# A change to a kernel

A Trainium2 kernel in raw Bass. Each change is traced through the code before it is run; then its result is given, and at the end why.

## The inputs

From the reference program:

~~~python
D_MODEL = 1024
BATCH = 1
SEQ = 256
DEPTH = 1
A_HEADS = 8
A_HEAD_DIM = 64
A_WIDTH = A_HEADS * A_HEAD_DIM
MOBA_BLOCK = 256
MOBA_TOPK = 3
MOBA_Q_CHUNK = 32
B_HEADS = 8
B_NOPE = 64
B_ROPE = 32
B_V = 64
B_WIDTH = B_HEADS * B_V
Q_LORA = 256
KV_LORA = 128
MLA_Q_BLOCK = 128
PEER_HEADS = 8
PEER_NKEYS = 128
PEER_EXPERTS = PEER_NKEYS * PEER_NKEYS
PEER_HALF = 128
PEER_QDIM = 2 * PEER_HALF
PEER_TOPK = 16
PEER_TOKEN_CHUNK = 128
ROPE_THETA = 10000.0
RMS_EPS = 1e-6
IN_WIDTHS = (A_WIDTH, A_WIDTH, A_WIDTH, Q_LORA, KV_LORA, B_ROPE, D_MODEL, D_MODEL)
IN_TOTAL = 3 * A_WIDTH + Q_LORA + KV_LORA + B_ROPE + 2 * D_MODEL
DEPTH_2 = 2
PLE_DIM = 256
N_EVEN = (DEPTH_2 + 1) // 2
N_ODD = DEPTH_2 // 2
A_WIDTH_2 = D_MODEL // 2
A_GROUPS = 4
A_GROUP_DIM = A_WIDTH_2 // A_GROUPS
A_CHUNK = 128
B_HEADS_2 = 4
B_HEAD_DIM = (D_MODEL // 2) // B_HEADS_2
B_WIDTH_2 = B_HEADS_2 * B_HEAD_DIM
B_CONV = 4
B_CHUNK = 64
C_HEADS = 8
C_HEAD_DIM = D_MODEL // (2 * C_HEADS)
Q_BLOCK = 128
def setup_inputs(seed=0):
    out = dict(first_inputs(seed))
    for name, value in second_inputs(seed + 1).items():
        if name != "x":
            out[name + "_2"] = value
    return out
def setup_inputs(seed=0):
    import zlib
    import numpy as np
    out = dict(_drawn_inputs(seed))
    spreads = {}
    factors = {'mix_norm_g': 7.725,
     'q_norm_g': 8.0,
     'kv_norm_g': 8.0,
     'ffn_norm_g': 26.08,
     'gmlp_v_gain_2': 3.643,
     'gdn_a_log_2': 3.092,
     'attn_q_gain_2': 2.991,
     'attn_k_gain_2': 3.301,
     'diff_lambda_2': 5.582,
     'ln_ple_2': 5.002}
    for name, (base, spread) in spreads.items():
        noise = np.random.default_rng([zlib.crc32(name.encode()), seed]).standard_normal(out[name].shape)
        drawn = base * np.exp(spread * noise) if base else spread * noise
        out[name] = __import__('jax').numpy.asarray(drawn.astype(out[name].dtype))
    for name, factor in factors.items():
        out[name] = (out[name] * factor).astype(out[name].dtype)
    return out
~~~

## The kernel

This version passes the check below. Parts that the changes do not touch are left out, as marked.

~~~python
from contextlib import ExitStack
import math
import numpy as np
import concourse.bass as bass
from concourse import mybir
# ... lines 6 to 11 stand in the diff
ALU = mybir.AluOpType
AX_X = mybir.AxisListType.X
P = 128
SEQ, D = 256, 1024
NT = SEQ // P
# ... lines 17 to 22 left out
B_DK = B_NOPE + B_ROPE
Q_LORA, KV_LORA = 256, 128
VC_W = 512 + Q_LORA + KV_LORA + B_ROPE
PE_H, NKEYS, TOPK = 8, 128, 16
G_H, G_DK, G_CH = 4, 128, 64
# ... lines 28 to 33 stand in the diff
LAM_INIT = 0.8 - 0.6 * math.exp(-0.3)
RING = 4
AHEAD = 3
GAINS = ["mix", "ffn", "ln_e", "mlp0", "ple0", "ln_o", "mlp1", "ple1", "final"]
TURNS = ["mix", "ffn", "ffn", "ln_e", "mlp0", "ple0", "ln_o", "mlp1", "ple1"]
# ... lines 39 to 58 left out
def chunk_plan():
# ... lines 60 to 78 left out
    cols("u", "expert_u", range(NKEYS))
    rows("v", "expert_v", range(NKEYS), 0, D)
# ... lines 81 to 105 left out
U0, V0 = FIRST["u"], FIRST["v"]
HALF = NKEYS // 2
QUAD = 4
STEPS = SEQ // QUAD
# ... lines 110 to 167 left out
def program(nc, ins, out):
    ctx = ExitStack()
    with ctx:
        base = -(-nc.sbuf_base // 32) * 32
        def at(name, offset, shape, dtype=F32):
            return nc.alloc_sbuf_tensor_at(name, shape, dtype, offset=base + offset)
        sems = {}
        def sem(name):
            name = SHARED.get(name, (name, 0))[0]
            if name not in sems:
                sems[name] = ctx.enter_context(nc.semaphore(name))
            return sems[name]
        def upto(name, value):
            return value + SHARED.get(name, (name, 0))[1]
        KB = 1024
        BIG, HT, MISC = 48 * KB, 176 * KB, 192 * KB
        w_raw = at("w_raw", 0, [P, RING, 1024])
        w_hi = at("w_hi", 16 * KB, [P, RING, 1024], F32R)
        w_lo = at("w_lo", 32 * KB, [P, RING, 1024], F32R)
        hT = at("hT", HT, [P, 2, KD, SEQ], F32R)
# ... lines 188 to 194 stand in the diff
        ident = small("ident", [P, P])
        iota_row = small("iota_row", [P, P])
# ... lines 197 to 211 stand in the diff
        causal = at("causal", GT_AT, [P, 3 * P])
        causal1 = at("causal1", HOT2 + 2 * KB, [P, 3 * P])
        WST = at("WST", HOT2, [P, M_G, P])
        masks = at("masks", GT_AT, [P, 6, P])
        ones = at("ones", HOT2 + 3 * KB + KB // 2, [P, P])
        dist = at("dist", IS1, [P, 3 * P])
        ss = small("ss", [P, 2, 2])
        ms = small("ms", [P, 2])
        rstd = small("rstd", [P, 2])
        minus_half = small("minus_half", [P, 16])
        gsum = small("gsum", [P, 8])
        gvar = small("gvar", [P, 8])
        kdf = small("kdf", [P, 8])
        eps_warm = small("eps_warm", [P, 2])
        epsc, warm = eps_warm[:, 0:1], eps_warm[:, 1:2]
        rows_f = small("rows_f", [P, N_FREQ])
        pos_i = small("pos_i", [P, 2], I32)
        pos_f = small("pos_f", [P, 2])
        stat = small("stat", [P, 64])
        sq16 = small("sq16", [P, 16])
        sq32 = small("sq32", [P, 32])
        gc = small("gc", [P, 8])
        egc = small("egc", [P, 8])
        gl = small("gl", [P, 16])
        mx1 = small("mx1", [P, 16, 2])
        sum1 = small("sum1", [P, 16, 2])
# ... lines 238 to 240 left out
        def big(name, kb, shape, dtype=F32):
            assert kb * KB + 4 * int(np.prod(shape[1:])) <= 128 * KB, name
            return at(name, BIG + int(kb * KB), shape, dtype)
        X = big("X", 120, [P, NT, D])
# ... lines 245 to 272 left out
        act_e = big("act_e", 0, [P, NKEYS, SEQ])
        QPT = big("QPT", 64, [P, 16, SEQ])
        KST = big("KST", 80, [P, 16, NKEYS])
        SC = big("SC", 88, [P, NT, 16, NKEYS])
# ... lines 277 to 289 left out
        XB = at("XB", HT + 4 * KB, [P, NT, D])
# ... lines 291 to 355 left out
        acc = [ctx.enter_context(nc.psum_tensor(f"acc{i}", [P, 512], F32)) for i in range(4)]
        col = [ctx.enter_context(nc.psum_tensor(f"col{i}", [P, 512], F32)) for i in range(2)]
        mb = [ctx.enter_context(nc.psum_tensor(f"mb{i}", [P, 512], F32)) for i in range(2)]
# ... lines 359 to 370 left out
            n = 8 * GAINS.index(TURNS[turn]) + k
            return cols[:, n:n + 1]
        def have_rstd(eng, which, t=NT - 1):
            eng.wait_ge(sem("rstd"), NT * which + t + 1)
        iota_ps = acc[0][:, 0:P]
        first_ps = acc[0][:, P:P + SEQ]
        index_ps = acc[1]
        is_ps = acc[1]
        gelu_ps = [acc[2], acc[3]]
        sum_ps = [acc[2][:, SEQ:2 * SEQ], acc[3][:, SEQ:2 * SEQ]]
        ba = stat[:, 0:16].rearrange("p (t n) -> p t n", t=NT)
        inv1 = stat[:, 8:40].rearrange("p (w t) -> p w t", t=NT)
        head_r = col[0][:, 0:32]
        head_gain = col[1][:, 0:2 * C_DH]
        sp_x, sp_d, sp_r = stat[:, 40:48], sq32[:, 0:8], sq32[:, 16:24]
# ... lines 386 to 418 left out
        def _(sp):
            sp.dma_start(X[:, 0, :], x_dram[:, 0, :]).then_inc(sem("x0_in"), 16)
# ... lines 421 to 433 left out
            while j < len(PLAN):
# ... lines 435 to 441 left out
                if j == FIRST["query"] + 8:
                    sp.wait_ge(sem("ev_wout"), upto("ev_wout", 4))
                    sp.dma_start(x_spill, X[:, :, :]).then_inc(sem("x_spilled"), 16)
                if j == FIRST["zba"]:
                    used(sp, V0 + 1)
                    sp.wait_ge(sem("x_spilled"), 16)
                    sp.dma_start(XB[:, :, :], x_spill).then_inc(sem("x_back"), 16)
                    sp.wait_ge(sem("gate"), STEPS)
# ... lines 450 to 464 left out
            for b in range(4):
                t, c = b // 2, slice((b % 2) * 512, (b % 2 + 1) * 512)
                sp.wait_ge(sem("x_ple1"), upto("x_ple1", b + 1))
                sp.dma_start(out_dram[:, t, c], X[:, t, c]).then_inc(sem("stored"), 16)
# ... lines 469 to 471 left out
        def _(pe):
# ... lines 473 to 722 left out
            def u_chunk(q, r):
# ... lines 724 to 726 left out
                slot = (U0 + q) % RING
                chunk_in(U0 + q, r)
# ... lines 729 to 732 left out
                    mm(both, wh[:, k, :], hT[:, :, k, :], start=k == 0, stop=k == KD - 1,
                       skip_group_check=True)
                    m = mm(both[:, 0, :], wl[:, k, :], hT_hi[:, k, :], start=False,
                           stop=k == KD - 1, skip_group_check=True)
# ... lines 737 to 747 stand in the diff
                    n = r * 4 + q
                    hi, lo = (W0_hi, W0_lo) if first and q < 2 else (W_hi, W_lo)
                    pe.wait_ge(sem("W_hi"), n + 1)
                    pe.wait_ge(sem("W_lo"), n + 1)
                    row_chunk(V0 + q, r, lambda t: hi[:, q, t * P:(t + 1) * P],
                              lambda t: lo[:, q, t * P:(t + 1) * P],
                              first and q == 0, last and q == 3,
                              second_half=(lambda: pe.wait_ge(sem("u_gated"), STEPS))
# ... lines 756 to 766 left out
            for n in range(LOOPED, HALF):
                if n == HALF - 2:
# ... lines 769 to 776 left out
            for s in range(STEPS):
                gates(s)
                u_chunk(s % 4, (HALF + s) // 4)
            v_round(0, first=True)
            with pe.Fori(1, NKEYS // 4 - 1) as r:
                v_round(r)
            v_round(NKEYS // 4 - 1, last=True)
# ... lines 784 to 794 left out
            def token_major():
# ... lines 796 to 799 left out
                fills("tok", maps[0:4])
# ... lines 801 to 803 left out
                fills("tok", maps[4:6], n0=4)
# ... lines 805 to 1134 left out
        def _(act):
            f = nc.scalar.activation
            counts = {}
            def then(ins, name):
                counts[name] = counts.get(name, 0) + 1
                ins.then_inc(sem(name), 1)
                act.wait_ge(sem(name), upto(name, counts[name]))
            def split(j, i=0):
                s = j % RING
                act.wait_ge(sem(f"raw{s}"), upto(f"raw{s}", (j // RING + 1 + i) * 16))
                if j >= RING:
                    used(act, j - RING, i)
                w = PLAN[j][4] if j < len(PLAN) else D
                f(w_hi[:, s, 0:w], w_raw[:, s, 0:w], ACT.Copy).then_inc(sem(f"hi{s}"), 1)
# ... lines 1149 to 1160 left out
            def turned(turn, dst=hT_hi, first=None):
                for k in range(KD):
                    if k % 2 == 0:
                        act.wait_ge(sem("xnT"), 4 * (turn - (turn > T_EXPERTS)) + k // 2 + 1)
                    f(dst[:, k, :], banks_of(turn)[k // 2][:, (k % 2) * SEQ:(k % 2 + 1) * SEQ],
                      ACT.Copy, scale=gain_of(turn, k)).then_inc(sem("hT_hi"), 1)
                    if first and k == 1:
                        first()
            def evacuate(g, dst, func, ev, which):
                have_rstd(act, which)
                for t in range(NT):
                    for n in range(2):
                        acc_full(act, g, 2 * t + n)
                        o = dst(t, n)
                        f(o, acc[2 * t + n][:, 0:o.shape[1]], func,
                          scale=rstd[:, t:t + 1]).then_inc(sem(ev), 1)
            halves = lambda m: lambda t, n: m[:, t, n * 512:(n + 1) * 512]
            def stream_hi(name, fills=range(4)):
                for b in fills:
                    act.wait_ge(sem(name + "_T"), upto(name + "_T", b + 1))
                    f(hT_hi[:, 2 * b:2 * b + 2, :].rearrange("p k s -> p (k s)"), mb[b % 2][:, :],
                      ACT.Copy).then_inc(sem(name + "_H"), 1)
            act.wait_ge(sem("eps"), 1)
            nc.scalar.dma_start(X[:, 1, :], x_dram[:, 1, :]).then_inc(sem("x1_in"), 16)
# ... lines 1185 to 1203 left out
            f(stat[:, 4:6], stat[:, 0:2], ACT.Sqrt, bias=epsc[:, 0:1], scale=1.0 / Q_LORA).then_inc(
                sem("crms"), 1)
            f(stat[:, 6:8], stat[:, 2:4], ACT.Sqrt, bias=epsc[:, 0:1], scale=1.0 / KV_LORA).then_inc(
                sem("crms"), 1)
            split_to(FIRST["ga"] + 5)
            for b in range(4):
                act.wait_ge(sem("qa_T"), upto("qa_T", b + 1))
                f(QTA[:, 2 * b:2 * b + 2, :].rearrange("p a s -> p (a s)"), mb[b % 2][:, :],
                  ACT.Copy, scale=-A_DH ** -0.5 if b < 2 else 1.0).then_inc(sem("qa_E"), 1)
# ... lines 1213 to 1215 left out
            def copy_probs(u, dst, full, free, n, signal):
# ... lines 1217 to 1219 left out
                f(dst[:, n % 2, :], mb[n % 2][:, 0:3 * P], ACT.Copy).then_inc(sem(signal), 1)
            def gate_b(half):
                for t in range(NT):
# ... lines 1223 to 1226 left out
                    f(GB[:, t, half * 512:(half + 1) * 512], acc[2 + t][:, :], ACT.Copy,
                      scale=rstd[:, t:t + 1]).then_inc(sem("ev_gb"), 1)
            for u in range(A_H + B_H):
# ... lines 1230 to 1232 left out
                f(Pr[:, u % 2, 0:P], Sm[:, u % 2, 0:P], ACT.Exp, bias=mx[:, u, 0:1], scale=-1.0,
                  accum_out=sums[:, u, 0:1]).then_inc(sem("exp0"), 1)
                f(Pr[:, u % 2, P:3 * P], Sm[:, u % 2, P:3 * P], ACT.Exp, bias=mx[:, u, 1:2],
                  scale=-1.0, accum_out=sums[:, u, 1:2]).then_inc(sem("exp"), 1)
                if u == 1:
                    for n in range(2):
                        acc_full(act, "kvup", 2 + n)
                        kv = acc[2 + n][:, :].rearrange("p (h d) -> p h d", h=4)
                        f(KF[:, 1, 4 * n:4 * n + 4, 0:B_NOPE], kv[:, :, 0:B_NOPE], ACT.Copy)
                        f(VB[:, 1, 4 * n:4 * n + 4, :], kv[:, :, B_NOPE:], ACT.Copy).then_inc(
# ... lines 1243 to 1251 left out
                if 12 <= u <= 13:
                    b = u - 12
                    act.wait_ge(sem("yA_T"), b + 1)
                    f(yA_hi[:, 2 * b:2 * b + 2, :].rearrange("p k s -> p (k s)"), mb[(u + 1) % 2][:, :],
                      ACT.Copy).then_inc(sem("yA_H"), 1)
# ... lines 1257 to 1269 left out
            def key_scores(b):
                for t in range(NT):
                    act.wait_ge(sem("scT"), 2 * b + t + 1)
                    f(SC[:, t, 4 * b:4 * b + 4, :].rearrange("p a n -> p (a n)"), mb[t][:, :],
                      ACT.Copy, scale=rstd[:, t:t + 1]).then_inc(sem("sc"), 1)
            for n in range(16):
                if n == 3:
                    for k in range(KD):
                        if k % 2 == 0:
                            act.wait_ge(sem("fullT"), k + 2)
                        f(hT_hi[:, k, :], block_of(T_EXPERTS, k), ACT.Copy).then_inc(
                            sem("hT_hi"), 1)
                split_to(FIRST["query"] + n + 4)
                if n in (6, 9, 13):
                    key_scores((6, 9, 13).index(n))
                used(act, FIRST["query"] + n)
                f(QPT[:, n, :], col[n % 2][:, 0:SEQ], ACT.Copy).then_inc(sem("qp"), 1)
            def u_chunk(q, r):
# ... lines 1288 to 1295 stand in the diff
                    act.wait_ge(sem("u_gated"), s - 1)
                x = f(gelu_ps[s % 2][:, 0:known], sum_ps[s % 2][:, 0:known], ACT.Gelu)
# ... lines 1298 to 1303 stand in the diff
                    key_scores(3)
                u_chunk(q, 0)
            with act.Fori(1, LOOPED // 4 - 1) as r:
                for q in range(4):
                    u_chunk(q, r)
            for n in range(LOOPED - 4, HALF):
# ... lines 1310 to 1315 stand in the diff
            for s in range(STEPS - 1):
                u_chunk_gated(s)
            def first_hi(q):
                f(W0_hi[:, q, :], act_e[:, q, :], ACT.Copy).then_inc(sem("W_hi"), 1)
            act.wait_ge(sem("gated"), STEPS)
            first_hi(0)
            first_hi(1)
            u_chunk_gated(STEPS - 1)
            def gated_hi(r, q):
                c = 4 * r + q % 4 if q < 4 else 4 * (r + 1) + q % 4
                q, n = q % 4, r if q < 4 else r + 1
                if not (isinstance(c, int) and c < 4):
                    used(act, V0 + q, n - 1)
                f(W_hi[:, q, :], act_e[:, c, :], ACT.Copy).then_inc(sem("W_hi"), 1)
            def v_round(r, count=4):
                for q in range(4):
                    split(V0 + q + AHEAD, r)
                    if q < count:
                        gated_hi(r, q + 2)
            act.wait_ge(sem("u_gated"), STEPS)
            v_round(0)
            with act.Fori(1, NKEYS // 4 - 1) as r:
                v_round(r)
            v_round(NKEYS // 4 - 1, count=2)
            done[0] = FIRST["zba"] + AHEAD
# ... lines 1341 to 1347 left out
            for t in range(NT):
                x = f(RD[:, t, :], ident[:, :], ACT.Copy, scale=r12[:, t:t + 1])
# ... lines 1350 to 1353 left out
            for t in range(NT):
                acc_full(act, "zba", 2 * t + 1)
                f(stat[:, 8 * t:8 * t + 8], acc[2 * t + 1][:, 0:8], ACT.Copy,
                  scale=r12[:, t:t + 1]).then_inc(sem("ba"), 1)
# ... lines 1358 to 1363 left out
            for t in range(NT):
                acc_full(act, "zba", 2 * t)
                f(Z[:, t, :], acc[2 * t][:, :], ACT.Silu, scale=r12[:, t:t + 1]).then_inc(
# ... lines 1367 to 1385 left out
            for t in range(NT):
                act.wait_ge(sem("gdiff"), 2 * t + 1)
                f(decA[:, t, :, :], decA[:, t, :, :], ACT.Exp, scale=-1.0).then_inc(sem("dec"), 1)
# ... lines 1389 to 1394 left out
            def times_egc(dst, src, ready, name):
                act.wait_ge(sem(ready), upto(ready, 1))
                for t in range(NT):
                    for h in range(G_H):
                        x = f(dst[:, t, h, :], src[:, t, h, :], ACT.Copy,
                              scale=egc[:, 4 * t + h:4 * t + h + 1])
                x.then_inc(sem(name), 1)
            def odd_maps(ns):
                for n in ns:
                    act.wait_ge(sem("fT_T"), upto("fT_T", n + 1))
                    f(fT[:, n % 4, n // 4, :, :].rearrange("p h d -> p (h d)"), mb[1][:, :],
                      ACT.Copy).then_inc(sem("fT_A"), 1)
# ... lines 1407 to 1413 left out
            for t in range(NT):
                acc_full(act, "uv", 2 * t)
                f(UV[:, t, 0:512], acc[2 * t][:, :], ACT.Gelu_apprx_tanh,
                  scale=r12[:, t:t + 1]).then_inc(sem("ev_uv"), 1)
                acc_full(act, "uv", 2 * t + 1)
                for g in range(M_G):
                    x = f(UV[:, t, 512 + g * P:512 + (g + 1) * P],
                          acc[2 * t + 1][:, g * P:(g + 1) * P], ACT.Gelu_apprx_tanh,
                          scale=r12[:, t:t + 1], accum_out=gsum[:, 4 * t + g:4 * t + g + 1])
# ... lines 1423 to 1435 left out
            for s, (result, _, _, _) in enumerate(SOLVE):
# ... lines 1437 to 1442 left out
                for t in range(NT):
                    if result in PLAIN:
                        n = NT * s + t
                        act.wait_ge(sem("sv"), n + 1)
                        f(plain[result][:, t, :, :].rearrange("p h f -> p (h f)"),
                          solve_banks[n % 6][:, :], ACT.Copy).then_inc(sem("sv_A"), 1)
# ... lines 1449 to 1455 left out
            def delta_hi(t):
                act.wait_ge(sem("oc_T"), upto("oc_T", 3 + t))
                f(hT_hi[:, 4:8, t * P:(t + 1) * P], mb[t][:, :].rearrange("p (k s) -> p k s", k=4),
                  ACT.Copy).then_inc(sem("oc_H"), 1)
# ... lines 1460 to 1507 left out
            def head_squares(g):
                for t in range(NT):
                    for n in range(2):
                        act.wait_ge(sem("raw_" + g), upto("raw_" + g, 2 * t + n + 1))
                        f(SQ[:, t, n * 512:(n + 1) * 512], acc[2 * t + n][:, :], ACT.Square,
                          scale=rstd[:, t:t + 1]).then_inc(sem("ev_" + g), 1)
            for m, nxt in enumerate(("k1", "v1")):
# ... lines 1515 to 1524 left out
                f(sq32[:, :], sq32[:, :], ACT.Sqrt, bias=epsc[:, 0:1], scale=1.0 / C_DH).then_inc(
                    sem("qk_root"), 1)
            for b in range(4):
                act.wait_ge(sem("qm_T"), upto("qm_T", b + 1))
                f(QKT[:, 2 * b:2 * b + 2, :].rearrange("p a s -> p (a s)"), mb[b % 2][:, :],
                  ACT.Copy).then_inc(sem("qm_E"), 1)
# ... lines 1531 to 1540 left out
            def o1_hi(b, bank):
                act.wait_ge(sem("o1_T"), b + 1)
                f(hT_hi[:, 2 * b:2 * b + 2, :].rearrange("p k s -> p (k s)"), bank[:, :],
                  ACT.Copy).then_inc(sem("o1_H"), 1)
            for h in range(C_H):
                for w in (2 * h, 2 * h + 1):
# ... lines 1547 to 1551 left out
                    f(PR1[:, w % 4, P:3 * P], S1[:, w % 2, P:3 * P], ACT.Exp, bias=mx1[:, w, 1:2],
                      scale=-1.0, accum_out=sum1[:, w, 1:2]).then_inc(sem("exp1"), 1)
# ... lines 1554 to 1573 left out
        def _(pool):
            g = nc.gpsimd
            counts = {}
            def then(ins, name):
                counts[name] = counts.get(name, 0) + 1
                ins.then_inc(sem(name), 1)
                pool.wait_ge(sem(name), upto(name, counts[name]))
# ... lines 1581 to 1593 left out
            def rest(j, i=0):
# ... lines 1595 to 1599 left out
                g.tensor_tensor(w_lo[:, s, 0:w], w_raw[:, s, 0:w], w_hi[:, s, 0:w].bitcast(F32),
                                ALU.subtract).then_inc(sem(f"lo{s}"), 1)
            def block_masks():
                pool.wait_ge(sem("gate"), STEPS)
# ... lines 1604 to 1650 left out
            def rotate_key():
# ... lines 1652 to 1661 left out
                g.tensor_tensor(rk[4], rk[0], rk[1], ALU.subtract).then_inc(sem("rope_k"), 1)
                g.tensor_tensor(rk[5], rk[2], rk[3], ALU.add).then_inc(sem("rope_k"), 1)
# ... lines 1664 to 1668 left out
            def rotate_queries():
# ... lines 1670 to 1679 left out
                g.tensor_tensor(x1, rq[0], rq[1], ALU.subtract).then_inc(sem("rope_p"), 1)
                pool.wait_ge(sem("rope_p"), 5)
                g.tensor_tensor(x2, rq[2], rq[3], ALU.add).then_inc(sem("rope_q"), 1)
# ... lines 1683 to 1730 left out
            while j < len(PLAN):
# ... lines 1732 to 1768 left out
                for n in range(4):
                    if j == FIRST["out_o"] + (3, 4, 4, 5)[n]:
                        r = sq16[:, 4 * n:4 * n + 4]
                        pool.wait_ge(sem("o1_ss"), upto("o1_ss", n + 1))
                        then(g.tensor_scalar(r, r, 1.0 / P, EPS, ALU.mult, ALU.add), "pool")
# ... lines 1774 to 1777 left out
                if j in (FIRST["out_e"] + 5, FIRST["out_e"] + 6):
# ... lines 1779 to 1781 left out
                    then(g.tensor_scalar(r, r, EPS, None, ALU.add), "pool")
# ... lines 1783 to 1786 left out
        def _(dve):
            v = nc.vector
            counts = {}
            def then(ins, name="dve"):
                counts[name] = counts.get(name, 0) + 1
                ins.then_inc(sem(name), 1)
                dve.wait_ge(sem(name), upto(name, counts[name]))
# ... lines 1794 to 1796 left out
            def over(ap, shape, axis):
                return ap.unsqueeze(axis).to_broadcast(shape)
            def hi_lo(hi, lo, src, name):
                then(v.tensor_copy(hi, src))
                then(v.tensor_tensor(lo, src, hi.bitcast(F32), ALU.subtract), name)
            def hi_lo_gain(hi, lo, src, gain, name):
                then(v.tensor_scalar(hi, src, gain, None, ALU.mult))
                then(v.scalar_tensor_tensor(out=lo, in0=src, scalar=gain, in1=hi.bitcast(F32),
                                            op0=ALU.mult, op1=ALU.subtract), name)
            def turned(turn, hi=hT_hi, lo=hT_lo, first=None):
                for k in range(KD):
                    if k % 2 == 0:
                        dve.wait_ge(sem("hT_hi"), KD * turn + k + 2)
                    v.scalar_tensor_tensor(
# ... lines 1811 to 1813 left out
                        op0=ALU.mult, op1=ALU.subtract).then_inc(sem("hT"), 1)
                    if first and k == 1:
                        first()
            def stream_T(name, fills=range(4)):
                for b in fills:
                    dve.wait_ge(sem(name + "_H"), upto(name + "_H", b + 1))
                    k = slice(2 * b, 2 * b + 2)
                    v.tensor_tensor(hT_lo[:, k, :].rearrange("p k s -> p (k s)"), mb[b % 2][:, :],
                                    hT_hi[:, k, :].bitcast(F32).rearrange("p k s -> p (k s)"),
                                    ALU.subtract).then_inc(sem(name + "_E"), 1)
# ... lines 1824 to 1828 left out
            def evac(g, dst, which=None):
                if which is not None:
                    have_rstd(dve, which)
                for t, n, a in banks(g):
                    o = dst(t, n)
                    if which is None:
                        i = v.tensor_copy(o, a[:, 0:o.shape[1]])
                    else:
                        i = v.tensor_scalar(o, a[:, 0:o.shape[1]], rstd[:, t:t + 1], None, ALU.mult)
# ... lines 1838 to 1848 stand in the diff
                    x.then_inc(sem("ev_" + g), 1)
            def copies(name, fill_dst):
                for b, dst in enumerate(fill_dst):
                    dve.wait_ge(sem(name + "_T"), upto(name + "_T", b + 1))
                    then(v.tensor_copy(dst, mb[b % 2][0:dst.shape[0], 0:dst.shape[1]]), name + "_E")
            dve.wait_ge(sem("cols_in"), 16)
            def first_lo():
                dve.wait_ge(sem("hi0"), 1)
                v.tensor_tensor(w_lo[:, 0, :], w_raw[:, 0, :], w_hi[:, 0, :].bitcast(F32),
                                ALU.subtract).then_inc(sem("lo0"), 1)
# ... lines 1859 to 1866 left out
            for ph in range(2):
                then(v.tensor_scalar(ang_k[:, :, ph, :], ang[:, :, ph, :], 1 / (2 * math.pi),
                                     0.25 * ph, ALU.mult, ALU.add))
            then(v.tensor_scalar(ang_k[:, :, :, :], ang_k[:, :, :, :], ROUND, None, ALU.add))
            then(v.tensor_scalar(ang_k[:, :, :, :], ang_k[:, :, :, :], ROUND, None, ALU.subtract))
            a_flat = ang[:, :, :, :].rearrange("p t a f -> p (t a f)")
            k_flat = ang_k[:, :, :, :].rearrange("p t a f -> p (t a f)")
            for turn in TURN:
                then(v.scalar_tensor_tensor(out=a_flat, in0=k_flat, scalar=-turn, in1=a_flat,
                                            op0=ALU.mult, op1=ALU.add))
            then(v.tensor_scalar(ang[:, :, 1, :], ang[:, :, 1, :], math.pi / 2, None, ALU.add))
# ... lines 1878 to 1880 left out
            def rotate(dst1, dst2, x1, x2, shape, axis, f0, f1, tmp, name):
                cos, sin = (ang[:, :, ph, f0:f1] if axis is None else
                            over(ang[:, :, ph, f0:f1], shape, axis) for ph in (1, 0))
# ... lines 1884 to 1886 left out
                then(v.tensor_tensor(dst1, tmp[0], tmp[1], ALU.subtract))
                then(v.tensor_tensor(dst2, tmp[2], tmp[3], ALU.add), name)
# ... lines 1889 to 1907 left out
            def masked(dst, src, mask, low, name):
                for t, (a, b) in enumerate(((0, P), (P, 3 * P))):
                    i = v.tensor_tensor_reduce(dst[:, a:b], src[:, a:b], mask[:, a:b], 1.0, -LOWEST,
                                               ALU.add, ALU.min, low[:, t:t + 1])
# ... lines 1912 to 1922 left out
            for u in range(A_H + B_H):
# ... lines 1924 to 1945 left out
                if 14 <= u <= 15:
                    b = u - 14
                    dve.wait_ge(sem("yA_H"), upto("yA_H", b + 1))
                    v.tensor_tensor(
                        yA_lo[:, 2 * b:2 * b + 2, :].rearrange("p k s -> p (k s)"), mb[(u + 1) % 2][:, :],
                        yA_hi[:, 2 * b:2 * b + 2, :].bitcast(F32).rearrange("p k s -> p (k s)"),
                        ALU.subtract).then_inc(sem("yA_E"), 1)
# ... lines 1953 to 1970 left out
            def merge_add(i):
# ... lines 1972 to 1974 left out
                v.tensor_tensor(M[:, t, c], acc[2 * t + n][:, :], M[:, t, c], ALU.add).then_inc(
# ... lines 1976 to 1998 left out
            for k in range(KD):
                if k % 2 == 0:
                    dve.wait_ge(sem("hT_hi"), KD * T_EXPERTS + k + 2)
                v.tensor_tensor(hT_lo[:, k, :], block_of(T_EXPERTS, k),
                                hT_hi[:, k, :].bitcast(F32), ALU.subtract).then_inc(sem("hT"), 1)
            summed = [0]
            def both_halves():
# ... lines 2006 to 2009 left out
                v.tensor_reduce(sum_ps[n % 2], col[n % 2][:, :].rearrange("p (a s) -> p s a", a=2),
                                AX_X, ALU.add).then_inc(sem("u_sum"), 1)
# ... lines 2012 to 2026 left out
            for b in range(4):
                for t in range(NT):
                    dve.wait_ge(sem("sc"), 2 * b + t + 1)
                    for n in range(4 * b, 4 * b + 4):
                        top16(tk_v[:, t, n, :], tk_i[:, t, n, :], SC[:, t, n, :], tk_s2[:, 0:NKEYS])
# ... lines 2032 to 2034 left out
            first = first_ps.rearrange("p (t h a) -> p t h a", t=NT, h=PE_H)
# ... lines 2036 to 2040 left out
            for t in range(NT):
                for h in range(PE_H):
                    then(v.tensor_tensor(tk_c[:, :].rearrange("p (a b) -> p a b", a=TOPK),
                                         over(first[:, t, h, :], [P, TOPK, TOPK], 2),
                                         over(tk_v[:, t, 2 * h + 1, :], [P, TOPK, TOPK], 1),
                                         ALU.add))
# ... lines 2047 to 2055 left out
            for m in range(2):
                for t in range(NT):
                    ix = index[:, t, :, :].rearrange("p (h m) a -> p m h a", m=2)[:, m]
                    e = tk_e[:, :, :, :].rearrange("p h k a -> p (h k) a")
                    then(v.tensor_tensor(
                        e, over(tk_pf[:, m, t, :, :].rearrange("p h k -> p (h k)"),
                                [P, PE_H * TOPK, TOPK], 2),
                        over(iota_ps[:, 0:TOPK], [P, PE_H * TOPK, TOPK], 1), ALU.is_equal))
                    both_halves()
                    then(v.tensor_tensor(tk_e[:, :, :, :], tk_e[:, :, :, :],
                                         over(ix, [P, PE_H, TOPK, TOPK], 2), ALU.mult))
                    both_halves()
                    then(v.tensor_reduce(tk_sel[:, m, t, :, :].rearrange("p h k -> p (h k)"), e,
                                         AX_X, ALU.add))
# ... lines 2070 to 2072 left out
            then(v.tensor_tensor(bv, bv, over(stat[:, 0:16], [P, 16, TOPK], 2), ALU.subtract),
                 "best")
            while summed[0] < HALF - 6:
                both_halves()
            dve.wait_ge(sem("best_exp"), upto("best_exp", 1))
            then(v.tensor_reduce(stat[:, 16:32], bv, AX_X, ALU.add))
            then(v.reciprocal(stat[:, 16:32], stat[:, 16:32]))
            then(v.tensor_tensor(bv, bv, over(stat[:, 16:32], [P, 16, TOPK], 2), ALU.mult), "picks")
# ... lines 2081 to 2087 stand in the diff
            keys = over(iota_ps, [P, QUAD, NKEYS], 1)
            is1 = is_ps[:, :].rearrange("p (t c) -> p t c", t=QUAD)
# ... lines 2090 to 2095 stand in the diff
            def second_hot(s):
                if s >= 2:
                    dve.wait_ge(sem("gate"), s - 1)
                tok = slice(QUAD * s, QUAD * s + QUAD)
# ... lines 2100 to 2114 stand in the diff
            def merge(s):
                dve.wait_ge(sem("gelu"), HALF + s + 1)
                dve.wait_ge(sem("gate_kept"), s + 1)
                dve.wait_ge(sem("gated"), s + 1)
                e = act_e[:, HALF + s, 0:QUAD * (s + 1)]
                v.tensor_tensor(e, gelu_ps[s % 2][:, 0:QUAD * (s + 1)], e, ALU.mult).then_inc(
                    sem("u_gated"), 1)
            def gated_lo(c, q, hi=W_hi, lo=W_lo):
                dve.wait_ge(sem("W_hi"), c + 1)
                v.tensor_tensor(lo[:, q, :], act_e[:, c, :], hi[:, q, :].bitcast(F32),
                                ALU.subtract).then_inc(sem("W_lo"), 1)
# ... lines 2126 to 2132 left out
            for s in range(STEPS):
                if s:
                    both_halves()
                if s + 2 < STEPS:
# ... lines 2137 to 2140 left out
                if s + 2 < STEPS:
# ... lines 2142 to 2145 left out
            merge(STEPS - 1)
            def weight_lo(j, i):
# ... lines 2148 to 2150 left out
                v.tensor_tensor(w_lo[:, s, :], w_raw[:, s, :], w_hi[:, s, :].bitcast(F32),
                                ALU.subtract).then_inc(sem(f"lo{s}"), 1)
            with dve.Fori(0, NKEYS // 4 - 1) as r:
                for q in range(4):
                    gated_lo(r * 4 + q + 2, (q + 2) % 4)
                    weight_lo(V0 + q + AHEAD, r)
            for q in range(4):
                if q < 2:
# ... lines 2159 to 2165 stand in the diff
            for t in range(NT):
                have_rstd(dve, R_LAST, t)
                for h in range(2):
                    c = slice(h * 512, (h + 1) * 512)
                    v.scalar_tensor_tensor(
                        out=X[:, t, c], in0=X[:, t, c], scalar=rstd[:, t:t + 1],
# ... lines 2172 to 2179 left out
            then(v.tensor_tensor(th(sp_x), th(sp_a), over(rows[:, R_DT:R_DT + 4], [P, NT, 4], 1),
                                 ALU.add))
            then(v.tensor_scalar(sp_e, sp_x, -1.0, None, ALU.mult))
            then(v.tensor_tensor(sp_e, sp_e, sp_x, ALU.min), "sp")
            def softplus():
                dve.wait_ge(sem("sp_exp"), upto("sp_exp", 1))
                then(v.tensor_scalar(sp_u, sp_e, 1.0, None, ALU.add), "sp")
                then(v.tensor_scalar(sp_d, sp_u, 1.0, None, ALU.subtract))
# ... lines 2188 to 2192 left out
            for n in range(12):
# ... lines 2194 to 2200 left out
                for back in range(1, 4):
                    then(v.scalar_tensor_tensor(out=y[:, back:], in0=x[:, 0:SEQ - back],
                                                scalar=tap[3 - back], in1=y[:, back:], op0=ALU.mult,
                                                op1=ALU.add), "conv" if back == 3 else "dve")
            dve.wait_ge(sem("sp_ln"), upto("sp_ln", 1))
            then(v.tensor_tensor(sp_r, sp_r, sp_l, ALU.mult))
            then(v.tensor_tensor(sp_sum, sp_r, sp_low, ALU.add))
            then(v.scalar_tensor_tensor(out=sp_sum, in0=sp_x, scalar=0.0, in1=sp_sum, op0=ALU.max,
                                        op1=ALU.add))
            dve.wait_ge(sem("alog"), upto("alog", 1))
            then(v.tensor_scalar(sp_sum, sp_sum, -1.0, None, ALU.mult))
            then(v.tensor_tensor(th(stat[:, 16:24]), th(sp_sum),
                                 over(stat[:, 60:64], [P, NT, 4], 1), ALU.mult), "g_ready")
            token = [m[:, t, :, :].rearrange("p h d -> p (h d)") for m in (Qt, Kt, Vt)
                     for t in range(NT)]
            copies("tok", token[0:4])
# ... lines 2217 to 2219 left out
            for t in range(NT):
                dve.wait_ge(sem("gcT"), upto("gcT", t + 1))
                then(v.tensor_copy(gc[:, 4 * t:4 * t + 4], col[t][:, 0:4]), "gc")
                then(v.tensor_tensor(DG[:, t, :, :], over(ident[:, :], [P, 4, P], 1),
                                     over(col[t][:, 0:4], [P, 4, P], 2), ALU.mult), "diag")
# ... lines 2225 to 2227 left out
            for t in range(NT):
                dve.wait_ge(sem("gcrow"), upto("gcrow", t + 1))
                row = col[t][:, :].rearrange("p (h f) -> p h f", h=4)
                then(v.tensor_tensor(D0[:, t, :, :], row, over(gc[:, 4 * t:4 * t + 4], [P, 4, P], 2),
# ... lines 2232 to 2323 left out
            def delta_lo(t):
                dve.wait_ge(sem("oc_H"), upto("oc_H", 3 + t))
                s = slice(t * P, (t + 1) * P)
                v.tensor_tensor(hT_lo[:, 4:8, s], mb[t][:, :].rearrange("p (k s) -> p k s", k=4),
                                hT_hi[:, 4:8, s].bitcast(F32), ALU.subtract).then_inc(
# ... lines 2329 to 2361 left out
            def mlp(layer):
                j0 = FIRST[f"mlp{layer}"]
                f0 = layer * D_FF // P
                def squares(blk, s):
# ... lines 2366 to 2368 left out
                    v.tensor_tensor(H_lo[:, s, :], H_q[s], H_hi[:, s, :].bitcast(F32),
                                    ALU.subtract).then_inc(sem("H"), 1)
# ... lines 2371 to 2380 left out
            def gated_projection(layer):
                turned(T_PLE[layer])
                for b in range(5):
# ... lines 2384 to 2387 left out
                    if b:
                        dve.wait_ge(sem("dve"), counts["dve"] - (b < 4))
                        t, c = (b - 1) // 2, slice(((b - 1) % 2) * 512, ((b - 1) % 2 + 1) * 512)
                        v.tensor_tensor(X[:, t, c], acc[b - 1][:, :], X[:, t, c], ALU.add).then_inc(
# ... lines 2392 to 2469 left out
            def o1_lo(b, bank):
                dve.wait_ge(sem("o1_H"), upto("o1_H", b + 1))
                k = slice(2 * b, 2 * b + 2)
                v.tensor_tensor(hT_lo[:, k, :].rearrange("p k s -> p (k s)"), bank[:, :],
                                hT_hi[:, k, :].bitcast(F32).rearrange("p k s -> p (k s)"),
                                ALU.subtract).then_inc(sem("o1_E"), 1)
# ... lines 2476 to 2506 left out
            for t in range(NT):
                for n in range(2):
# ... lines 2509 to 2513 left out
                    v.tensor_tensor(X[:, t, c], (acc[2 + t], col[t])[n][:, :], X[:, t, c],
                                    ALU.add).then_inc(sem("ev_out_o"), 1)
# ... lines 2516 to 2518 left out
def kernel(**inputs):
# ... lines 2520 to 2535 left out
    keys = np.stack([a["peer_sub_keys_1"][0], a["peer_sub_keys_2"][0]], 1)
# ... lines 2537 to 2578 left out
~~~

## The check

Each version is built for the chip and then run in the instruction-level simulator with its race detector on. The run must end, and the outputs must be finite and agree with the reference within bounds. A version can fail by a data race, a semaphore race, a deadlock, NaN or inf, wrong values, a read of memory that it has not written, or a refusal by the build. The simulator fills memory that was never written with NaN and refuses most reads of bytes that still belong to an earlier tile. The race detector takes semaphore waits and drains, with what follows from them, as order. Queue order serves between TensorE's matmuls and transposes, except in the row-tile case below; on another engine it does not order a compute instruction's write after an earlier compute instruction's read, whatever the distance. It also counts as data races, when nothing orders them, two engines on one PSUM bank and 32-partition quadrant, reads included; two matmuls from different row tiles of one tiling mode into one bank and quadrant; and two Pool instructions in which different Q7 cores both read or both write the same 16 partitions, the cores being counted from each operand's start partition. A wait on an engine's compute instruction covers its earlier compute instructions. Most reads of SBUF or PSUM bytes last written under another tensor's name are refused, padding included.

## Change 1, to the kernel above

~~~diff
--- before.py
+++ after.py
@@ -6,6 +6,7 @@
 F32 = mybir.dt.float32
 F32R = mybir.dt.float32r
 BF16 = mybir.dt.bfloat16
+FP16 = mybir.dt.float16
 U32 = mybir.dt.uint32
 I32 = mybir.dt.int32
 ACT = mybir.ActivationFunctionType
@@ -28,6 +29,7 @@
 M_G = 4
 C_H, C_DH = 8, 64
 ROUND = 1.5 * 2.0 ** 23
+GATE = 2.0 ** 15
 TURN = [6.28125, 0.00193500518798828125, 2 * math.pi - 6.28125 - 0.00193500518798828125]
 D_FF = 4 * D
 PLE = 256
@@ -188,7 +190,7 @@
         hT_hi, hT_lo = hT[:, 0], hT[:, 1]
         misc_at = [MISC]
         def small(name, shape, dtype=F32):
-            size = (2 if dtype == BF16 else 4) * int(np.prod(shape[1:]))
+            size = (2 if dtype in (BF16, FP16) else 4) * int(np.prod(shape[1:]))
             t = at(name, misc_at[0], shape, dtype)
             misc_at[0] += -(-size // 32) * 32
             return t
@@ -197,15 +199,18 @@
         cols = small("cols", [P, C_ALL])
         GT_AT = misc_at[0]
         gT = small("gT", [P, SEQ])
-        small("spare", [P, SEQ])
+        gL = small("gL", [P, SEQ])
         i1T = small("i1T", [P, SEQ], BF16)
         i2T = small("i2T", [P, SEQ], BF16)
         HOT2 = misc_at[0]
-        hot2 = small("hot2", [P, 2, 4, NKEYS])
+        hot2 = small("hot2", [P, 2, 4, NKEYS], FP16)
+        small("hot2_spare", [P, 2, 4, NKEYS], FP16)
         IS1 = misc_at[0]
-        small("spare1", [P, SEQ])
+        gH = small("gH", [P, SEQ], FP16)
+        small("spare1", [P, SEQ], FP16)
         HOT1 = misc_at[0]
-        hot1 = small("hot1", [P, 2, 4, NKEYS])
+        hot1_hi = small("hot1_hi", [P, 2, 4, NKEYS], FP16)
+        hot1_lo = small("hot1_lo", [P, 2, 4, NKEYS], FP16)
         small("spare2", [P, SEQ])
         W0_hi = at("W0_hi", HOT2, [P, 2, SEQ], F32R)
         W0_lo = at("W0_lo", HOT1, [P, 2, SEQ], F32R)
@@ -737,11 +742,14 @@
                 m.then_inc(sem(f"used{slot}"), 1)
             def gates(s):
                 pe.wait_ge(sem("hot"), s + 1)
+                pe.wait_ge(sem("hot_lo"), s + 1)
                 if s >= 2:
                     pe.wait_ge(sem("gated"), s - 1)
+                    pe.wait_ge(sem("gate_kept"), s - 1)
                 for t in range(QUAD):
-                    m = mm(mb[s % 2][:, t * P:(t + 1) * P], hot2[:, s % 2, t, :],
-                           hot1[:, s % 2, t, :], start=True, stop=True)
+                    o = mb[s % 2][:, t * P:(t + 1) * P]
+                    mm(o, hot2[:, s % 2, t, :], hot1_hi[:, s % 2, t, :], start=True, stop=False)
+                    m = mm(o, hot2[:, s % 2, t, :], hot1_lo[:, s % 2, t, :], start=False, stop=True)
                 m.then_inc(sem("gate"), 1)
             def v_round(r, first=False, last=False):
                 for q in range(4):
@@ -1288,8 +1296,24 @@
                 split(U0 + q + AHEAD, r)
                 act.wait_ge(sem("u_sum"), r * 4 + q + 1)
                 f(act_e[:, r * 4 + q, :], sum_ps[q % 2], ACT.Gelu).then_inc(sem("gelu"), 1)
+            def hot_lo(s):
+                act.wait_ge(sem("hot1"), s + 1)
+                if s >= 2:
+                    act.wait_ge(sem("gate"), s - 1)
+                for t in range(QUAD):
+                    x = f(hot1_lo[:, s % 2, t, :], is_ps[:, t * NKEYS:(t + 1) * NKEYS], ACT.Copy,
+                          scale=gL[:, QUAD * s + t:QUAD * s + t + 1])
+                x.then_inc(sem("hot_lo"), 1)
+            def keep_gates(s):
+                act.wait_ge(sem("gate"), s + 1)
+                known = HALF + s
+                tok = slice(QUAD * s, QUAD * s + QUAD)
+                gate = mb[s % 2][:, :].rearrange("p (t c) -> p c t", t=QUAD)
+                f(act_e[:, known:NKEYS, tok], gate[:, known:NKEYS, :], ACT.Copy).then_inc(
+                    sem("gate_kept"), 1)
             def u_chunk_gated(s):
                 n, known = HALF + s, QUAD * (s + 1)
+                keep_gates(s)
                 split(U0 + n + AHEAD)
                 act.wait_ge(sem("u_sum"), n + 1)
                 if s >= 2:
@@ -1298,6 +1322,8 @@
                 if known < SEQ:
                     x = f(act_e[:, n, known:SEQ], sum_ps[s % 2][:, known:SEQ], ACT.Gelu)
                 x.then_inc(sem("gelu"), 1)
+                if s + 2 < STEPS:
+                    hot_lo(s + 2)
             assert done[0] == U0 + AHEAD
             for q in range(4):
                 if q == 1:
@@ -1310,6 +1336,8 @@
                 if n == HALF - 6:
                     act.wait_ge(sem("best"), upto("best", 1))
                     f(tk_bv[:, :, :, :], tk_bv[:, :, :, :], ACT.Exp).then_inc(sem("best_exp"), 1)
+                if n >= HALF - 2:
+                    hot_lo(n - (HALF - 2))
                 u_chunk(n % 4, n // 4)
             act.wait_ge(sem("x_spilled"), 16)
             act.wait_ge(sem("pk_E"), upto("pk_E", 2))
@@ -1838,11 +1866,14 @@
                     (then if (t, n) == (1, 1) else go)(i, "ev_" + g)
             def half(m):
                 return lambda t, n: m[:, t, n * 512:(n + 1) * 512]
-            def residual(g, old=X):
+            def residual(g, old=X, unscale=1.0):
                 for t, n, a in banks(g):
                     c = slice(n * 512, (n + 1) * 512)
                     if g.startswith("mlp"):
                         x = v.scalar_tensor_tensor(out=X[:, t, c], in0=a[:, :], scalar=rsq[:, t:t + 1],
+                                                   in1=old[:, t, c], op0=ALU.mult, op1=ALU.add)
+                    elif unscale != 1.0:
+                        x = v.scalar_tensor_tensor(out=X[:, t, c], in0=a[:, :], scalar=unscale,
                                                    in1=old[:, t, c], op0=ALU.mult, op1=ALU.add)
                     else:
                         x = v.tensor_tensor(X[:, t, c], a[:, :], old[:, t, c], ALU.add)
@@ -2081,7 +2112,9 @@
             while summed[0] < HALF - 2:
                 both_halves()
             dve.wait_ge(sem("pk_T"), upto("pk_T", 1))
-            then(v.tensor_copy(gT[:, :], mb[0][:, 0:SEQ]))
+            then(v.tensor_scalar(gT[:, :], mb[0][:, 0:SEQ], GATE, None, ALU.mult))
+            then(v.tensor_copy(gH[:, :], gT[:, :]))
+            then(v.tensor_tensor(gL[:, :], gT[:, :], gH[:, :], ALU.subtract))
             then(v.tensor_copy(i1T[:, :], mb[0][:, SEQ:2 * SEQ]), "pk_E")
             dve.wait_ge(sem("pk_T"), upto("pk_T", 2))
             then(v.tensor_copy(i2T[:, :], mb[1][:, 0:SEQ]), "pk_E")
@@ -2090,6 +2123,7 @@
             def first_hot(s):
                 if s:
                     dve.wait_ge(sem("hot"), s)
+                    dve.wait_ge(sem("hot_lo"), s)
                 tok = slice(QUAD * s, QUAD * s + QUAD)
                 v.tensor_tensor(is1, keys, over(i1T[:, tok], [P, QUAD, NKEYS], 2),
                                 ALU.is_equal).then_inc(sem("hot1"), 1)
@@ -2100,15 +2134,13 @@
                 v.tensor_tensor(hot2[:, s % 2, :, :], keys, over(i2T[:, tok], [P, QUAD, NKEYS], 2),
                                 ALU.is_equal).then_inc(sem("hot2"), 1)
                 dve.wait_ge(sem("hot1"), s + 1)
-                v.tensor_tensor(hot1[:, s % 2, :, :], is1, over(gT[:, tok], [P, QUAD, NKEYS], 2),
+                v.tensor_tensor(hot1_hi[:, s % 2, :, :], is1, over(gT[:, tok], [P, QUAD, NKEYS], 2),
                                 ALU.mult).then_inc(sem("hot"), 1)
             def apply_gates(s):
                 dve.wait_ge(sem("gate"), s + 1)
                 known = HALF + s
                 tok = slice(QUAD * s, QUAD * s + QUAD)
                 gate = mb[s % 2][:, :].rearrange("p (t c) -> p c t", t=QUAD)
-                v.tensor_copy(act_e[:, known:NKEYS, tok], gate[:, known:NKEYS, :]).then_inc(
-                    sem("gate_kept"), 1)
                 dve.wait_ge(sem("gelu"), known)
                 e = act_e[:, 0:known, tok]
                 v.tensor_tensor(e, gate[:, 0:known, :], e, ALU.mult).then_inc(sem("gated"), 1)
@@ -2159,7 +2191,7 @@
                     gated_lo(NKEYS - 2 + q, q + 2)
                 weight_lo(V0 + q + AHEAD, NKEYS // 4 - 1)
             dve.wait_ge(sem("x_back"), 16)
-            residual("v", XB)
+            residual("v", XB, 1.0 / GATE)
             dve.wait_ge(sem("ev_v"), upto("ev_v", 4))
             turned(T_EVEN)
             dve.wait_ge(sem("rows_in"), 16)
~~~

### Trace

1. Hunks in order.
- `FP16`, `GATE = 2**15`; `small` sizes FP16 at 2 bytes.
- Layout: `gL` replaces `spare`; `hot2` becomes FP16 plus a spare; `gH` (FP16) plus a spare at `IS1`; `hot1` splits into FP16 `hot1_hi`, `hot1_lo`.
- PE `gates(s)`: new waits on `hot_lo`, `gate_kept`; two matmuls per `t` into `mb[s % 2]`.
- ACT: `hot_lo(s)` reads `is_ps` (`acc[1]`) and `gL`, writes `hot1_lo`; `keep_gates(s)` reads `mb[s % 2]`, writes `act_e`, increments `gate_kept`; called from `u_chunk_gated` and the `n >= HALF - 2` trips.
- DVE `residual` gains `unscale`; `gT` is scaled by `GATE`, and `gH`, `gL` are formed.
- `first_hot` waits on `hot_lo`; `second_hot` writes `hot1_hi`; the copy leaves `apply_gates`; `residual("v", XB, 1.0 / GATE)`.

2. Layout in bytes per partition. `gL`: 256×4 = 1024, as `spare`. `hot2`: 2×4×128×4 = 4096 before, 2048 + 2048 now. `IS1`: 1024 before, 512 + 512 now. `HOT1`: 4096 before, 2048 + 2048 now. `GT_AT`, `HOT2`, `IS1`, `HOT1` keep their offsets and the total is unchanged.

3. First writers of new names. `gH` is written by `then(v.tensor_copy(gH, gT))` and read on the next line; `gL` by the subtract after it; each `then` waits. ACT reads `gL` after `act.wait_ge(sem("hot1"), s + 1)`, and `hot1` comes from a later DVE instruction, which covers the write of `gL`. `hot1_lo[:, s % 2]` is written by `hot_lo(s)` and read by `gates(s)` after `hot_lo >= s + 1`. No read precedes its write.

4. Operands and values. The gates are normalised by `reciprocal`, so `gT <= 32768`, inside the fp16 range (65504). `hot1_hi` is `is1 × gT` rounded to fp16, which equals `gH` where the mask is 1; `hot1_lo` carries the remainder. Both matmul operands are FP16, the output fp32 in PSUM. In `gates`, the pair `start=True, stop=False` then `start=False` finishes for one `t` before the next `start=True` clears the bank's bits, so each group sums intact; earlier groups keep their data. The factor 2^15 rides through `act_e` into the `v` accumulation and is taken out by `unscale`. The values look consistent.

5. The moved copy. Before, both reads of `mb[s % 2]` stood in `apply_gates` on DVE. Now:
- ACT `keep_gates(s)`: `act.wait_ge(sem("gate"), s + 1)`, then reads `gate[:, known:NKEYS, :]`.
- DVE `apply_gates(s)`: `dve.wait_ge(sem("gate"), s + 1)`, `dve.wait_ge(sem("gelu"), known)`, then reads `gate[:, 0:known, :]`.
`mb[i]` is `[P, 512]` fp32, 2 KiB, one bank, and both reads span all 128 partitions. The Trainium skill, "PSUM — Partial Sum Buffer", states that ScalarE and VectorE reading one bank and quadrant together collide, even on disjoint columns. Does anything order the two reads?

6. Trip s = 0: `known = 64`, bank `mb[0]`. `gelu >= 64` is met by `u_chunk` for n = 63, which ACT issues before `keep_gates(0)`. So DVE's wait does not cover ACT's read. ACT's read waits on `gate >= 1`, `x_spilled` and `pk_E`, none of which follows `gated >= 1`. The first DVE wait on `gate_kept` is in `merge(0)`, which also waits on `gated >= 1`, so it stands after `apply_gates(0)` in DVE's queue. Both reads are released by the same increment, `gate = 1`.

7. Could another DVE wait before `apply_gates(0)` reach past `keep_gates(0)`? The new one is `hot_lo >= s` in `first_hot(s)`. `hot_lo` counts 1 and 2 come at n = 62 and 63, before `keep_gates(0)`; count 3 comes from `hot_lo(2)` at the end of `u_chunk_gated(0)`. Only `first_hot(3)` waits for 3. The order of calls inside the DVE loop (lines 2137 to 2145) is left out; the printed guards `if s + 2 < STEPS` show trip s handling index s + 2, so `first_hot(3)` belongs to trip 1. `both_halves()` is skipped at s = 0. On the printed lines nothing orders the pair.

8. Middle and last trips. s = 30: `known = 94`, `mb[0]`; `gelu >= 94` comes from `u_chunk_gated(29)`, before `keep_gates(30)`. `first_hot(32)` waits `hot_lo >= 32`, raised by `hot_lo(31)` in `u_chunk_gated(29)`, also before. s = 63: `mb[1]`; ACT runs `act.wait_ge(sem("gated"), STEPS)` before `u_chunk_gated(STEPS - 1)`, so `keep_gates(63)` follows `apply_gates(63)` and that trip alone is ordered. Trips 0 to 62 leave the two readers of one bank unordered.

9. `is_ps`, bank `acc[1]`. `second_hot(s)` reads `is1` after `hot1 >= s + 1`; `hot_lo(s)` reads `is_ps` after the same `hot1 >= s + 1`. For s = 0: DVE's multiply and ACT's four copies are both released by `hot1 = 1`. ACT has no wait on `hot`, and DVE's wait on `hot_lo >= s` only guards the next write in `first_hot(s)`. At n = 62 ACT's earlier waits are `best` and `u_sum` of chunk 61; DVE summed up to `HALF - 2` = 62 chunks before the `gT` lines, so that increment precedes `second_hot(0)`. This is a second ACT-and-DVE read pair on one bank, met earlier than the one in step 6. The write side is guarded: `first_hot(1)` waits `hot >= 1` and `hot_lo >= 1`.

10. Buffer reuse. `hot_lo(s)` for s ≥ 2 waits `gate >= s - 1`, so `gates(s - 2)` has finished with that slot. `gates(s)` waits `gated` and `gate_kept >= s - 1` before it overwrites `mb[s % 2]`. Both are closed by those lines.

11. Deadlock? `gates(2)` needs `hot_lo >= 3`, from `u_chunk_gated(0)`, which needs `gate >= 1`, `u_sum >= 65` and `hot1 >= 3`. PE issues `gates(0)`, chunk 64, `gates(1)` before `gates(2)`. `u_sum = 65` comes from `both_halves()` in DVE trip 1, and `first_hot(2)` needs only `hot_lo >= 2`. `first_hot(3)` in trip 1 stands after that `both_halves()`. At the tail, `gated >= 64` needs `gates(63)`, which needs `hot_lo = 64` and `gate_kept >= 62`, both from trip 61. Counts: 2 + 62 = 64 increments of `hot_lo`, 64 of `gate_kept`. No cycle appears in the printed lines.

12. Weighing. Layout, first writes, values and counts hold. Two bank conflicts between ACT and DVE remain, and the check counts reads. The first met is on `acc[1]`, `hot_lo(0)` against `second_hot(0)`, with no semaphore path on any schedule; the one on `mb[s % 2]` follows on trips 0 to 62. The run is expected to stop on a data race.

Verdict before the run: it fails with a data race (chance of passing: 5 in 100).

### Result

The version failed with a data race.

~~~text
PsumBankConflict: PSUM bank conflict (core 0): Activation READ(acc1) and the earlier DVE READ(acc1) both use PSUM bank 1, partitions 0-31, and nothing orders them: the earlier instruction is DVE instruction #534 and engine Activation is only synchronized with DVE instructions through #532.
Prior Instruction I-11998 : DVE TensorTensor wait:S[hot1]>=1 out=[dt.float16@hot1_hi_64_set:[[1024, 128], [1, 512]]] in=[dt.float32@acc1_set:[[512, 128], [1, 512]], dt.float32@gT_56_set:[[256, 128], [1, 4], [0, 128]]] op=AluOpType.mult  update:S[hot]++1
Current Instruction I-8148 : ACT Activation wait:S[hot1]>=1 out=[dt.float16@hot1_lo_65_set:[[1024, 128], [1, 128]]] in=[dt.float32@acc1_set:[[512, 128], [1, 128]], 0, dt.float32@gL_57_set:[[256, 128], [1, 1]], 0] func=ActivationFunctionType.Copy 
~~~

## Trying a fix

Step 9 found it: DVE instruction #534 is `second_hot(0)` writing `hot1_hi`, and ACT's current instruction is `hot_lo(0)` writing `hot1_lo`. Both read `acc1` after `hot1` >= 1, while ACT knows DVE only through #532. Steps 5 to 8 found the same slip on `mb[s % 2]`.

~~~diff
--- before.py
+++ after.py
@@ -1298,5 +1298,5 @@
                 f(act_e[:, r * 4 + q, :], sum_ps[q % 2], ACT.Gelu).then_inc(sem("gelu"), 1)
             def hot_lo(s):
-                act.wait_ge(sem("hot1"), s + 1)
+                act.wait_ge(sem("hot"), s + 1)
                 if s >= 2:
                     act.wait_ge(sem("gate"), s - 1)
@@ -2139,4 +2139,5 @@
             def apply_gates(s):
                 dve.wait_ge(sem("gate"), s + 1)
+                dve.wait_ge(sem("gate_kept"), min(s + 1, STEPS - 1))
                 known = HALF + s
                 tok = slice(QUAD * s, QUAD * s + QUAD)
~~~

`hot` follows DVE's read of `acc[1]`, and `gate_kept` follows ACT's read of `mb[s % 2]`. Count 64 would deadlock, since `keep_gates(63)` stands after ACT's wait for `gated` >= 64; `min` stops at 63. Trips 0 to 62 need `hot` >= s + 2 first, likely raised in trip s - 1 or before the loop. The left-out loop order and values not yet tested remain the risk. Chance of passing: 84 in 100.

The patched version passed the check.

The pass confirms that both pairs are now ordered, with no deadlock and values within bounds; it was not run on a chip. This cures the fault: ACT's and DVE's reads of one bank, on `acc[1]` and on `mb[s % 2]`, can no longer overlap. The second wait was not tested alone, so no run proves it needed. The forecast's "likely raised in trip s - 1 or before the loop" rested on left-out lines.

## Why change 1 failed

The deciding rule is in the Trainium skill, "PSUM — Partial Sum Buffer": two engines that access one bank and 32-partition quadrant at the same time collide, read against read included. The same page reports error status 1004 and wrong data for colliding readers, so on a chip the run would go wrong whenever the two reads overlap (not run). Before the change, on the printed lines, DVE alone wrote and read the mask and alone read the gates.

The trace in hindsight. Steps 5 and 9 decided it, and both hold: step 5 gives the rule, and step 9 the pair in the message. Step 1 is wrong where its wording has `keep_gates` called in the `n >= HALF - 2` trips: those trips call `hot_lo` alone, and `keep_gates` is called only from `u_chunk_gated`, as steps 6 to 8 use it. Step 9's claim that its pair is met before the one on `mb[0]` is settled by the message. The `mb[s % 2]` conflict of steps 5 to 8 was not reached by the failing run, and the patched version orders it before any run could show it. The patched version ran to its end with values within bounds, which agrees with steps 4 and 11, though its waits are not quite those that step 11 traced. Steps 7 and 11 rested in part on the left-out call order of the DVE loop, and step 11's place for `u_sum = 65` rested also on any calls of `both_halves()` in left-out lines.

To carry over. When a change moves or adds a reader of a PSUM tensor on another engine, list all accesses to that bank, reads and writes alike, and check that semaphore waits order every two of them that stand on different engines and share a 32-partition quadrant; even a ScalarE read and a VectorE read need that order.
